# Rescheduling of the modulation (adaLN) matmul filler, its deferred finishing steps and the overflow branch around MoE routing

A Trainium2 kernel in Tile, reviewed for correctness before it was run.

## The reference

~~~python
import jax, jax.numpy as jnp
from jax import lax
import numpy as np
D_MODEL = 1024
BATCH = 1
SEQ = 256
DEPTH = 2
D_CONV = D_MODEL // 2
D_POOL = D_MODEL // 2
CONV_K = 31
POOL_WINDOWS = (2, 4, 8, 16)
N_POOL_GROUPS = len(POOL_WINDOWS)
POOL_GROUP = D_POOL // N_POOL_GROUPS
POOL_OUT_GROUP = D_MODEL // N_POOL_GROUPS
N_BRANCHES = 2
D_IN = 2 * D_CONV + D_POOL + N_BRANCHES * D_MODEL
N_EXPERT_GROUPS = 4
EXPERTS_PER_GROUP = 8
N_EXPERTS = N_EXPERT_GROUPS * EXPERTS_PER_GROUP
TOP_K = 2
D_EXPERT = D_MODEL // 4
N_MOD = 6
EPS = 1e-6
kernel_name = "hybrid_conformer_pool_hmoe_adaln"
def rms_norm(x, g):
    xf = x.astype(jnp.float32)
    y = xf * lax.rsqrt(jnp.mean(xf * xf, axis=-1, keepdims=True) + EPS)
    return (y * g.astype(jnp.float32)).astype(x.dtype)
def layer_norm(x, g, b):
    xf = x.astype(jnp.float32)
    mu = jnp.mean(xf, axis=-1, keepdims=True)
    var = jnp.mean(jnp.square(xf - mu), axis=-1, keepdims=True)
    y = (xf - mu) * lax.rsqrt(var + EPS)
    return (y * g.astype(jnp.float32) + b.astype(jnp.float32)).astype(x.dtype)
def modulate(h, shift, scale):
    return h * (1 + scale[:, None, :]) + shift[:, None, :]
def conformer_conv_branch(u, conv_w, conv_b, ln_g, ln_b, w_pw, b_pw):
    a, g = jnp.split(u, 2, axis=-1)
    v = a * jax.nn.sigmoid(g)
    v = lax.conv_general_dilated(
        v, conv_w[:, None, :], window_strides=(1,), padding=[(CONV_K - 1, 0)],
        dimension_numbers=("NWC", "WIO", "NWC"), feature_group_count=D_CONV) + conv_b
    v = jax.nn.silu(layer_norm(v, ln_g, ln_b))
    return v @ w_pw + b_pw
def causal_window_mean(u, w):
    s_len = u.shape[1]
    cs = jnp.cumsum(u.astype(jnp.float32), axis=1)
    shifted = jnp.pad(cs, ((0, 0), (w, 0), (0, 0)))[:, :s_len]
    count = jnp.minimum(jnp.arange(1, s_len + 1), w).astype(jnp.float32)
    return ((cs - shifted) / count[None, :, None]).astype(u.dtype)
def pool_branch(u, pool_w, pool_scale):
    b, s, _ = u.shape
    ug = u.reshape(b, s, N_POOL_GROUPS, POOL_GROUP)
    pooled = jnp.stack([causal_window_mean(ug[:, :, gi], w)
                        for gi, w in enumerate(POOL_WINDOWS)], axis=2) - ug
    y = jnp.einsum("bsgc,gco->bsgo", pooled, pool_w).reshape(b, s, D_MODEL)
    return y * pool_scale
def hierarchical_moe(h, w_rg, b_rg, w_re, b_re, w_g, w_u, w_d):
    b, s, d = h.shape
    t = h.reshape(b * s, d)
    n_tok = t.shape[0]
    group_probs = jax.nn.softmax((t @ w_rg + b_rg).astype(jnp.float32), axis=-1)
    p_group, g_idx = lax.top_k(group_probs, 1)
    exp_logits = (t @ w_re + b_re).astype(jnp.float32).reshape(n_tok, N_EXPERT_GROUPS, EXPERTS_PER_GROUP)
    in_group = jnp.take_along_axis(exp_logits, g_idx[:, :, None], axis=1)[:, 0]
    p_exp, e_idx = lax.top_k(jax.nn.softmax(in_group, axis=-1), TOP_K)
    weights = p_group * p_exp / jnp.sum(p_exp, axis=-1, keepdims=True)
    expert_id = g_idx * EXPERTS_PER_GROUP + e_idx
    combine = jnp.sum(jax.nn.one_hot(expert_id, N_EXPERTS, dtype=jnp.float32) * weights[..., None],
                      axis=1).astype(h.dtype)
    out = jnp.zeros_like(t)
    for gi in range(N_EXPERT_GROUPS):
        sl = slice(gi * EXPERTS_PER_GROUP, (gi + 1) * EXPERTS_PER_GROUP)
        act = jax.nn.silu(jnp.einsum("td,edh->teh", t, w_g[sl])) * jnp.einsum("td,edh->teh", t, w_u[sl])
        out = out + jnp.einsum("teh,ehd->td", act * combine[:, sl, None], w_d[sl])
    return out.reshape(b, s, d)
def setup_inputs(seed: int = 0) -> dict:
    key = jax.random.key(seed)
    ks = jax.random.split(key, 24)
    f32 = jnp.float32
    nrm = lambda k, shape, scale: (jax.random.normal(k, shape, f32) * scale)
    return {
        "x": nrm(ks[0], (BATCH, SEQ, D_MODEL), 1.0),
        "c": nrm(ks[1], (BATCH, D_MODEL), 1.0),
        "mixer_norm_g": 1.0 + nrm(ks[2], (DEPTH, D_MODEL), 0.05),
        "w_ada": nrm(ks[3], (DEPTH, D_MODEL, N_MOD * D_MODEL), 0.5 * D_MODEL ** -0.5),
        "b_ada": nrm(ks[4], (DEPTH, N_MOD * D_MODEL), 0.02),
        "w_in": nrm(ks[5], (DEPTH, D_MODEL, D_IN), D_MODEL ** -0.5),
        "conv_w": nrm(ks[6], (DEPTH, CONV_K, D_CONV), CONV_K ** -0.5),
        "conv_b": nrm(ks[7], (DEPTH, D_CONV), 0.02),
        "conv_ln_g": 1.0 + nrm(ks[8], (DEPTH, D_CONV), 0.05),
        "conv_ln_b": nrm(ks[9], (DEPTH, D_CONV), 0.02),
        "w_conv_out": nrm(ks[10], (DEPTH, D_CONV, D_MODEL), D_CONV ** -0.5),
        "b_conv_out": nrm(ks[11], (DEPTH, D_MODEL), 0.02),
        "pool_w": nrm(ks[12], (DEPTH, N_POOL_GROUPS, POOL_GROUP, POOL_OUT_GROUP), POOL_GROUP ** -0.5),
        "pool_scale": 1.0 + nrm(ks[13], (DEPTH, D_MODEL), 0.1),
        "w_out": nrm(ks[14], (DEPTH, D_MODEL, D_MODEL), D_MODEL ** -0.5),
        "ffn_norm_g": 1.0 + nrm(ks[15], (DEPTH, D_MODEL), 0.05),
        "w_router_group": nrm(ks[16], (DEPTH, D_MODEL, N_EXPERT_GROUPS), D_MODEL ** -0.5),
        "b_router_group": nrm(ks[17], (DEPTH, N_EXPERT_GROUPS), 0.01),
        "w_router_expert": nrm(ks[18], (DEPTH, D_MODEL, N_EXPERTS), D_MODEL ** -0.5),
        "b_router_expert": nrm(ks[19], (DEPTH, N_EXPERTS), 0.01),
        "w_expert_gate": nrm(ks[20], (DEPTH, N_EXPERTS, D_MODEL, D_EXPERT), D_MODEL ** -0.5),
        "w_expert_up": nrm(ks[21], (DEPTH, N_EXPERTS, D_MODEL, D_EXPERT), D_MODEL ** -0.5),
        "w_expert_down": nrm(ks[22], (DEPTH, N_EXPERTS, D_EXPERT, D_MODEL), D_EXPERT ** -0.5),
        "final_norm_g": 1.0 + nrm(ks[23], (D_MODEL,), 0.05),
    }
def reference(x, c, mixer_norm_g, w_ada, b_ada, w_in, conv_w, conv_b, conv_ln_g, conv_ln_b,
              w_conv_out, b_conv_out, pool_w, pool_scale, w_out, ffn_norm_g,
              w_router_group, b_router_group, w_router_expert, b_router_expert,
              w_expert_gate, w_expert_up, w_expert_down, final_norm_g):
    c_act = jax.nn.silu(c)
    for l in range(DEPTH):
        mod = c_act @ w_ada[l] + b_ada[l]
        sh1, sc1, g1, sh2, sc2, g2 = jnp.split(mod, N_MOD, axis=-1)
        h = modulate(rms_norm(x, mixer_norm_g[l]), sh1, sc1)
        proj = h @ w_in[l]
        u_conv = proj[..., :2 * D_CONV]
        u_pool = proj[..., 2 * D_CONV:2 * D_CONV + D_POOL]
        gate_a, gate_b = jnp.split(jax.nn.sigmoid(proj[..., 2 * D_CONV + D_POOL:]), N_BRANCHES, axis=-1)
        y_a = conformer_conv_branch(u_conv, conv_w[l], conv_b[l], conv_ln_g[l], conv_ln_b[l],
                                    w_conv_out[l], b_conv_out[l])
        y_b = pool_branch(u_pool, pool_w[l], pool_scale[l])
        mixed = gate_a * y_a + gate_b * y_b
        x = x + g1[:, None, :] * (mixed @ w_out[l])
        h2 = modulate(rms_norm(x, ffn_norm_g[l]), sh2, sc2)
        x = x + g2[:, None, :] * hierarchical_moe(h2, w_router_group[l], b_router_group[l],
                                                  w_router_expert[l], b_router_expert[l],
                                                  w_expert_gate[l], w_expert_up[l], w_expert_down[l])
    return rms_norm(x, final_norm_g)
_drawn_inputs = setup_inputs
def setup_inputs(seed=0):
    import zlib
    import numpy as np
    out = dict(_drawn_inputs(seed))
    spreads = {}
    factors = {'mixer_norm_g': 2.668,
     'conv_b': 5.169,
     'conv_ln_g': 3.905,
     'conv_ln_b': 7.336,
     'b_conv_out': 6.111,
     'b_router_group': 25.222,
     'b_router_expert': 19.291}
    for name, (base, spread) in spreads.items():
        noise = np.random.default_rng([zlib.crc32(name.encode()), seed]).standard_normal(out[name].shape)
        drawn = base * np.exp(spread * noise) if base else spread * noise
        out[name] = __import__('jax').numpy.asarray(drawn.astype(out[name].dtype))
    for name, factor in factors.items():
        out[name] = (out[name] * factor).astype(out[name].dtype)
    return out
~~~

## The kernel before

This version passed the check below.

Parts that the change does not touch are left out, as marked.

~~~python
from contextlib import ExitStack
import concourse.bass as bass
import concourse.tile as tile
from concourse import mybir
from concourse._compat import with_exitstack
F32 = mybir.dt.float32
F32R = mybir.dt.float32r
BF = mybir.dt.bfloat16
I32 = mybir.dt.int32
U32 = mybir.dt.uint32
AF = mybir.ActivationFunctionType
OP = mybir.AluOpType
AX = mybir.AxisListType
E = mybir.EngineType
PSUM = bass.MemoryType.PSUM
P = 128
D = 1024
KC = D // P
SEQ = 256
TT = SEQ // P
DEPTH = 2
DCONV = 512
CONV_K = 31
WINDOWS = (2, 4, 8, 16)
NG = 4
EPG = 8
NE = NG * EPG
DE = 256
EPS = 1e-6
CAP = 64
SPC = 256
NCHUNK = SEQ * 2 // SPC
LAST = SEQ * 2 - CAP
RING = 14
SPARE = {"X0": ("mixers", 84), "wh": ("mixers", 84), "hT": ("mixers", 24), "bigA": ("routed", 84), "bigB": ("routed", 84)}
RC = 8 + NE
BIG = 3.0e38
LEAD = 2
START = {0: ((0, 0), 0, 1, 4, 2, 5, 3, 6, 7, (0, 1), (1, 0), (1, 1)),
         1: ((0, 0), (0, 1), 0, 1, 4, 2, 5, 3, 6, 7, (1, 0), (1, 1))}
DIV_DVE = {0, 1, 2, 3}
FILL = (12, 24)
TAPS1, TAPS2 = 7, 6
ON_DVE = {2, 4, 6, 8, 30, 32, 34, 35, 36, 38}
@with_exitstack
def trunk(ctx, tc, x, c, mixer_norm_g, w_ada, b_ada, w_in, conv_w, conv_b, conv_ln_g, conv_ln_b,
          w_conv_out, b_conv_out, pool_w, pool_scale, w_out, ffn_norm_g,
          w_router_group, b_router_group, w_router_expert, b_router_expert,
          w_expert_gate, w_expert_up, w_expert_down, final_norm_g, out):
    nc = tc.nc
    cst = ctx.enter_context(tc.tile_pool(name="cst", bufs=1))
    ring = ctx.enter_context(tc.tile_pool(name="ring", bufs=RING))
    work = ctx.enter_context(tc.tile_pool(name="work", bufs=1))
    two = ctx.enter_context(tc.tile_pool(name="two", bufs=2))
    psA = ctx.enter_context(tc.tile_pool(name="psA", bufs=2, space=PSUM))
    psB = ctx.enter_context(tc.tile_pool(name="psB", bufs=2, space=PSUM))
    psT = ctx.enter_context(tc.tile_pool(name="psT", bufs=1, space=PSUM))
    psD = ctx.enter_context(tc.tile_pool(name="psD", bufs=3, space=PSUM))
    def pa(shape):
        return psA.tile(shape, F32, name="pa", tag="pa")
    def pb(shape):
        return psB.tile(shape, F32, name="pb", tag="pb")
    def pt(shape):
        return psT.tile(shape, F32, name="pt", tag="pt")
    def pd(shape):
        return psD.tile(shape, F32, name="pd", tag="pd")
    stream = []
    tiles = {}
    small = []
    held = {}
    spare = {}
    finished = set()
    state = {"issued": 0, "mixers": -1, "routed": -1}
    def plan(key, src, shape, q=None):
        stream.append((key, src, shape, q))
    def trickle():
        if small:
            dst, src = small.pop(0)
            nc.sync.dma_start(out=dst, in_=src)
    def room(key, q):
        if sum(k not in finished for k in held) < RING:
            held[key] = 1
            return ring.tile([P, 2048], F32, name="wt", tag="wt")
        if q is not None:
            for tag, (when, last) in SPARE.items():
                if state[when] >= key[1] and q < last and spare.get(tag) in (None, *finished):
                    spare[tag] = key
                    return work.tile([P, 2048], F32, name="wx", tag=tag)
    def issue():
        while state["issued"] < len(stream):
            key, src, (a, b), q = stream[state["issued"]]
            t = room(key, q)
            if t is None:
                return
            v = t[:, :a * b].rearrange("p (a b) -> p a b", b=b)
            if isinstance(src, tuple):
                v = v.rearrange("p (i k) h -> p i k h", i=2)
                for i, sr in enumerate(src):
                    nc.sync.dma_start(out=v[:, i], in_=sr)
            else:
                nc.sync.dma_start(out=v, in_=src)
            tiles[key] = v
            state["issued"] += 1
            trickle()
    def need(*keys):
        return [tiles[k] for k in keys]
# ... lines 107 to 145 left out
    late = {l: [(l, 3), (l, 4)] for l in range(DEPTH)}
    post = {0: [(0, 5), (1, 0), (1, 1)], 1: [(1, 5)]}
    for l in range(DEPTH):
        for a in pre[l]:
# ... lines 150 to 162 left out
        plan_out(l)
        for a in post[l]:
            plan_ada(*a)
        for e in range(0, NE, 2):
            plan_pair(l, e)
    cT = cst.tile([P, KC], F32, name="cT")
    nc.scalar.dma_start(out=cT, in_=c[0].rearrange("(p k) -> p k", k=KC))
    xs = cst.tile([P, TT, D], F32, name="xs")
    for tt in range(TT):
        nc.scalar.dma_start(out=xs[:, tt, :], in_=x[0, tt * P:(tt + 1) * P, :])
    idc = cst.tile([P, P + 4], F32, name="idc")
    ident = idc[:, 2:P + 2]
    ones = cst.tile([P, P], F32, name="ones")
    tri = cst.tile([P, P], BF, name="tri")
    onesb = cst.tile([P, P], BF, name="onesb")
    Q = cst.tile([P, 2, P], F32, name="Q")
    jmp = work.tile([P, P], I32, name="jmp", tag="xn")
# ... lines 180 to 187 left out
    io64 = cst.tile([P, NE], F32, name="io64")
    ioq = cst.tile([P, NE // 2, 2], F32, name="ioq")
    iob = cst.tile([P, NE // 2], F32, name="iob")
    iog = cst.tile([P, NG, EPG], F32, name="iog")
    io32 = cst.tile([P, NE], F32, name="io32")
    io256 = cst.tile([P, SPC], F32, name="io256")
# ... lines 194 to 200 left out
    mhalf = cst.tile([P, 2], F32, name="mhalf")
    nc.vector.memset(mhalf, -0.5)
    deps = cst.tile([P, 1], F32, name="deps")
    nc.vector.memset(deps, EPS)
    rc16 = cst.tile([P, 4, 16], F32, name="rc16")
    io16 = cst.tile([P, 16], F32, name="io16")
# ... lines 207 to 211 left out
    cact = cst.tile([P, KC], F32, name="cact")
    cb = cst.tile([P, KC, 32], F32, name="cb")
    nc.scalar.activation(cact, cT, AF.Silu)
    nc.vector.tensor_copy(cb, cact[:, :, None].to_broadcast([P, KC, 32]))
    L = [{} for _ in range(DEPTH)]
    def small_ada(l):
        s = L[l]
        s["bcol"] = cst.tile([P, 6, KC], F32, name=f"bcol{l}")
        small.append((s["bcol"], b_ada[l].rearrange("(m p k) -> p m k", p=P, k=KC)))
        for nm, v in (("mg", mixer_norm_g), ("fg", ffn_norm_g)):
            s[nm] = cst.tile([P, KC], F32, name=f"{nm}{l}")
            small.append((s[nm], v[l].rearrange("(p k) -> p k", k=KC)))
        for nm in ("A1", "B1", "A2", "B2"):
            s[nm] = cst.tile([P, KC], F32, name=f"{nm}{l}")
    def small_mix(l):
        s = L[l]
        rt = work.tile([P, 2 * P + D], F32, name="rows", tag="hT")
# ... lines 229 to 239 left out
        s["wr"] = wr = work.tile([P, KC, RC], F32, name="wr")
# ... lines 241 to 243 left out
        s["br"] = work.tile([P, RC], F32, name="br")
# ... lines 245 to 248 left out
    def vec_cols(l):
# ... lines 250 to 253 left out
        col = work.tile([P, 152], F32, name="cols")
# ... lines 255 to 261 left out
    pending = []
    def flush(keep=None):
        held = []
        while pending:
            m, f = pending.pop(0)
            if m == keep:
                held.append((m, f))
            else:
                f()
        pending.extend(held)
    def ada_gen(l, m):
# ... lines 273 to 284 left out
        part = two.tile([P, 512], F32, name="part", bufs=3)
# ... lines 286 to 293 left out
        def fin():
            if row:
                if m == 5:
                    bias(nc.vector)
                s["g1" if m == 2 else "g2"] = g = work.tile([P, D], F32, name="gb")
# ... lines 299 to 318 left out
    def rms_scale(tt, ss):
        sm = two.tile([P, 1], F32, name="sm")
        nc.vector.scalar_tensor_tensor(sm, ss[:, 0:1], ss[:, 1:2], deps, op0=OP.add, op1=OP.add)
        rs = two.tile([P, 1], F32, name="rs", bufs=4)
# ... lines 323 to 328 left out
    def mixer(l, mix, norm, g1):
        s = L[l]
        xn, rss = norm
        hT = [work.tile([P, KC, SEQ], F32R, name="hhl", tag=t) for t in ("bigA", "bigB")]
# ... lines 333 to 341 left out
        def modulate(kp):
            if kp % 2 == 0:
                st["ft"] = (mix, work)[kp // 2].tile([P, 4, SEQ], F32, name="hf", tag=("acc", "t1")[kp // 2])
# ... lines 345 to 359 left out
        vpad = work.tile([P, 4, 30 + SEQ], F32, name="vpad")
        upad = work.tile([P, 4, 16 + SEQ], F32, name="upad", tag="gb")
# ... lines 362 to 365 left out
        bufs = [tuple(work.tile([P, 2, 1024], F32R, name=nm, tag=tag) for nm, tag in pair)
                for pair in ((("whi0", "wh"), ("wlo0", "wl0")), (("whi1", "xn"), ("wlo1", "wl1")))]
        sp = {}
        def do_split(n, hf):
            if n >= len(seq):
                return
            w = tiles[seq[n]]
            b = w.shape[2] // 2
            if n == 19 and hf == 0:
                bufs.append(tuple(work.tile([P, 2, 1024], F32R, name=nm, tag=tag)
# ... lines 376 to 384 left out
        def mms(n, hf, between=None):
# ... lines 386 to 390 left out
            else:
                if n % 2 == 0 and hf == 0:
                    st["ps"] = [(pa, pb)[bp]([P, 2, SEQ]) for bp in range(2)]
                cols, ks = 2, range(4 * (n % 2), 4 * (n % 2) + 4)
            for c in range(cols):
                o = st["ps"][0][:, hf, :] if n < 4 else st["ps"][hf][:, c, :]
                bank = hf if n < 4 else c
                for k in ks:
                    kk = k - ks[0]
                    cs = slice(c * P, (c + 1) * P)
                    mm3(o, hi[:, kk, cs], lo[:, kk, cs], hT[0][:, k, :], hT[1][:, k, :],
                        k == 0 and bank == 0, k == KC - 1)
                if between and c == 0:
                    between()
        def evac(n):
# ... lines 406 to 423 left out
        def conv(q):
            c = 0 if q < 4 else min(TAPS1 * (q - 4), 26) if q < 8 else 26 + TAPS2 * (q - 8)
            d = 0 if q < 4 else min(TAPS1 * (q - 3), 26) if q < 8 else 26 + TAPS2 * (q - 7)
            for t, j in taps[c:26 if q == 7 else d]:
                src = vpad[:, j, t:t + SEQ]
                w = s["cw"][:, t, j:j + 1]
                if t == 0 and j % 2 == 0:
                    cacc.append(pd([P, 2, SEQ]))
                a = cacc[j // 2][:, j % 2, :]
# ... lines 433 to 440 left out
        def pool_sum(i):
            if i == 0:
                st["pw"] = work.tile([P, 7, n16], F32, name="pw", tag="hT")
# ... lines 444 to 447 left out
        def pool_mean(i):
            if i == 0:
                st["pooled"] = work.tile([P, 4, SEQ], F32, name="pooled", tag="t1")
# ... lines 451 to 466 left out
        def total(src):
            t = two.tile([P, 2, SEQ], F32, name="lt", tag="part", bufs=3)
# ... lines 469 to 471 left out
        def ln_a():
# ... lines 473 to 477 left out
            sq = work.tile([P, 4, SEQ], F32, name="sq", tag="vpad")
            nc.scalar.activation(sq, acc, AF.Square)
            st["sq"] = total(sq)
        def ln_b():
# ... lines 482 to 485 left out
            ve = two.tile([P, TT], F32, name="ve")
            nc.vector.tensor_scalar(ve, pv, 1.0 / DCONV, EPS, op0=OP.mult, op1=OP.add)
            rs = two.tile([P, TT], F32, name="rs2")
            nc.gpsimd.tensor_tensor(rs, ve, mhalf, op=OP.pow)
            rb = work.tile([P, TT, P], F32, name="rb", tag="vpad")
# ... lines 491 to 493 left out
        def ln_c():
# ... lines 495 to 498 left out
            ah = work.tile([P, 4, SEQ], F32R, name="ah", tag="vpad")
            al = work.tile([P, 4, SEQ], F32R, name="al", tag="t1")
# ... lines 501 to 507 left out
        with tc.manual_schedule(engines={E.PE, E.DVE, E.Activation, E.Pool}):
# ... lines 509 to 516 left out
            sg = work.tile([P, 4, SEQ], F32, name="sg", tag="t1")
            acc = mix.tile([P, 4, SEQ], F32, name="acc")
            for n in range(14):
                if n == 6:
                    st["mixed"] = work.tile([P, 8, SEQ], F32, name="mixed", tag="X0")
                if n == 11:
                    st["ga"] = work.tile([P, 8, SEQ], F32, name="ga", tag="hT")
                for hf in range(2):
                    mms(n, hf, ln_b if (n, hf) == (13, 1) else None)
                    if n == 0 and hf == 1:
                        vec_cols(l)
                    if n == 13:
# ... lines 529 to 536 left out
                    conv(2 * n + hf)
                    if hf == 0 and 7 <= n <= 10:
                        pool_mean(n - 7)
                    do_split(n + 2, hf)
                    if hf == 0 and 6 <= n <= 9:
                        pool_sum(n - 6)
                    if (n, hf) == (10, 1):
# ... lines 544 to 547 left out
                if n % 2:
                    flush(2 if n < 11 else None)
                if n == 0:
                    for _ in g1:
                        pass
                if n == 7 and l + 1 < DEPTH:
                    small_ada(l + 1)
            for _ in lates:
                pass
            mhl = [work.tile([P, 8, SEQ], F32R, name="mhl", tag=t) for t in ("bigA", "bigB")]
            ah, al = st["ah"], st["al"]
            cps = [(pa if q % 2 == 0 else pb)([P, 2, SEQ]) for q in range(4)]
            mt4 = mix.tile([P, 4, SEQ], F32, name="mt4", tag="acc")
# ... lines 561 to 571 left out
            for i in range(2):
                for m in range(8):
                    hi, lo = sp[14 + i, m // 4]
                    ms = slice(m % 4 * P, (m % 4 + 1) * P)
                    for jj in range(2):
                        j = 2 * i + jj
                        mm3(cps[m // 2][:, m % 2, :], hi[:, jj, ms], lo[:, jj, ms], ah[:, j, :], al[:, j, :],
                            j == 0 and m % 2 == 0, j == 3)
                    if i == 1 and m % 2:
                        mixed_a(m // 2)
                        if m > 1:
# ... lines 583 to 585 left out
                if i == 0:
                    flush()
            ps = [[pd([P, 512]), pd([P, 512])], [pd([P, 512]), pt([P, 512])]]
            def out_mm(i, tt, hs=range(2)):
# ... lines 590 to 595 left out
            def out_add(tt, hs=range(2)):
                for h in hs:
                    hs = slice(h * 512, (h + 1) * 512)
                    t = two.tile([P, 512], F32, name="ot", tag="part", bufs=3)
                    nc.vector.tensor_tensor(t, ps[tt][h], s["g1"][:, hs], op=OP.mult)
                    nc.vector.tensor_tensor(xs[:, tt, hs], xs[:, tt, hs], t, op=OP.add)
            for i in range(2):
                for tt in range(TT):
                    out_mm(i, tt)
                if i == 0:
                    do_split(18, 0)
                    do_split(18, 1)
                    mixed_b(3)
                    do_split(19, 0)
                    do_split(19, 1)
            router_prep(l)
        return out_mm, out_add
    def router_prep(l):
        s = L[l]
        b2 = work.tile([P, KC, RC], F32, name="b2", tag="t1")
        nc.vector.tensor_tensor(b2, s["wr"], s["B2"][:, :, None].to_broadcast([P, KC, RC]), op=OP.mult)
        b2s = two.tile([P, RC], F32, name="b2s", bufs=1)
        nc.vector.tensor_reduce(out=b2s, in_=b2.rearrange("p k e -> p e k"), axis=AX.X, op=OP.add)
        p = pd([P, RC])
        nc.tensor.matmul(p, ones, b2s, start=True, stop=True)
        s["lb2"] = work.tile([P, RC], F32, name="lb2")
        nc.vector.tensor_tensor(s["lb2"], p, s["br"], op=OP.add)
        nc.vector.tensor_tensor(s["wr"], s["wr"], s["A2"][:, :, None].to_broadcast([P, KC, RC]), op=OP.mult)
    def route(l, moe, out_mm, out_add):
        s = L[l]
        xT = work.tile([P, KC, SEQ], F32, name="xT", tag="wl1")
        xhl = [work.tile([P, TT, D], F32R, name="xhl", tag=t) for t in ("bigA", "bigB")]
        scr = work.tile([P, TT, D], F32, name="scr", tag="xn")
        rtile = work.tile([P, 4 * (30 + SEQ)], F32, name="rtile", tag="vpad")
        rtop = [0]
        def rt(name, shape, dt=F32):
            n = 1
            for d in shape[1:]:
                n *= d
            w = n // 2 if dt == BF else n
            v = rtile[:, rtop[0]:rtop[0] + w]
            rtop[0] += w
            if dt != F32:
                v = v.bitcast(dt)
            return v.rearrange(*{2: ("p a -> p a",), 3: ("p (a b) -> p a b",), 4: ("p (a b c) -> p a b c",)}[len(shape)],
                               **dict(zip("abc"[:len(shape) - 2], shape[1:-1])))
        lg = rt("lg", [P, TT, RC])
        gm = rt("gm", [P, TT, 8])
        gx = rt("gx", [P, TT, 8], U32)
        gi = rt("gi", [P, TT])
        pen = rt("pen", [P, TT, NE])
        lm = rt("lm", [P, TT, NE])
        em = rt("em", [P, TT, 8])
        ex = rt("ex", [P, TT, 8], U32)
        ei = rt("ei", [P, TT, 2])
        O = rt("O", [P, TT, 2, NE])
        O12 = rt("O12", [P, TT, NE], BF)
        L12 = rt("L12", [P, TT, NE], BF)
        ov = rt("ov", [P, TT, NE])
        px = rt("px", [P, TT, NE])
        po = rt("po", [P, TT, 2, NE])
        pk = rt("pk", [P, TT, 2])
        code = rt("code", [P, 2, TT, 2])
        so = rt("so", [P, NE])
        si = rt("si", [P, NE], I32)
        G2 = work.tile([P, 2, TT, SPC], F32R, name="G2", tag="t1")
        rss = []
        gens = [ada_gen(*a) for a in post[l]]
        def fill(n):
            while n and gens:
                if next(gens[0], 0) == 0:
                    gens.pop(0)
                else:
                    n -= 1
        sss = [two.tile([P, 2], F32, name="ss") for _ in range(TT)]
        tps, rps = {}, {}
        def trans(tt):
            v = xs[:, tt, :].rearrange("p (m k) -> p k m", k=KC)
            tps[tt] = [pa([P, 4, P]), pb([P, 4, P])]
            for h in range(2):
                for kk in range(4):
                    nc.tensor.transpose(tps[tt][h][:, kk, :], v[:, 4 * h + kk, :], ident)
        def evac(tt):
            ts = slice(tt * P, (tt + 1) * P)
            nc.scalar.copy(xT[:, :4, ts], tps[tt][0])
            nc.vector.tensor_copy(xT[:, 4:, ts], tps[tt][1])
        def split(tt, h):
            hs = slice(4 * h, 4 * h + 4)
            x = xs[:, tt, :].rearrange("p (m k) -> p k m", k=KC)[:, hs]
            hi, lo = (t[:, tt, :].rearrange("p (k m) -> p k m", k=KC)[:, hs] for t in xhl)
            return x, hi, lo
        def xn_hi(tt, h):
            x, hi, _ = split(tt, h)
            if tt and h:
                nc.vector.tensor_scalar(hi, x, rss[tt], None, op0=OP.mult)
            else:
                nc.scalar.activation(hi, x, AF.Identity, scale=rss[tt])
        def xn_lo(tt, h):
            x, hi, lo = split(tt, h)
            nc.vector.scalar_tensor_tensor(lo, x, rss[tt], hi.bitcast(F32), op0=OP.mult, op1=OP.subtract)
        def router(tt):
            p = rps[tt] = pa([P, RC])
            for k in range(KC):
                nc.tensor.matmul(p, xT[:, k, tt * P:(tt + 1) * P], s["wr"][:, k, :], start=k == 0, stop=k == KC - 1)
        def topk_a(tt):
            p = rps[tt]
            nc.vector.scalar_tensor_tensor(lg[:, tt, :], p, rss[tt], s["lb2"], op0=OP.mult, op1=OP.add)
            nc.vector.max(out=gm[:, tt, :], in_=lg[:, tt, :EPG])
            nc.vector.max_index(out=gx[:, tt, :], in_max=gm[:, tt, :], in_values=lg[:, tt, :EPG])
            nc.vector.tensor_copy(gi[:, tt:tt + 1], gx[:, tt, 0:1])
            nc.vector.tensor_scalar(pen[:, tt, :], iog.rearrange("p g e -> p (g e)"), gi[:, tt:tt + 1], -BIG,
                                    op0=OP.not_equal, op1=OP.mult)
        def topk_b(tt):
            nc.vector.tensor_tensor(lm[:, tt, :], lg[:, tt, EPG:], pen[:, tt, :], op=OP.add)
            nc.vector.max(out=em[:, tt, :], in_=lm[:, tt, :])
            nc.vector.max_index(out=ex[:, tt, :], in_max=em[:, tt, :], in_values=lm[:, tt, :])
            nc.vector.tensor_copy(ei[:, tt, :], ex[:, tt, 0:2])
            nc.vector.tensor_tensor(O[:, tt], io32[:, None, :].to_broadcast([P, 2, NE]),
                                    ei[:, tt, :, None].to_broadcast([P, 2, NE]), op=OP.is_equal)
            nc.vector.tensor_tensor(O12[:, tt, :], O[:, tt, 0], O[:, tt, 1], op=OP.add)
            nc.vector.tensor_scalar(pen[:, tt, :], io32, ei[:, tt, 0:1], None, op0=OP.is_gt)
            nc.vector.scalar_tensor_tensor(L12[:, tt, :], io32, ei[:, tt, 1:2], pen[:, tt, :], op0=OP.is_gt, op1=OP.add)
        def count():
            p = r["rp"] = pb([P, 4, NE])
            mm = []
            for tt in range(TT):
                mm += [(tt, onesb, L12[:, t2, :]) for t2 in range(TT)]
                mm += [(tt, onesb, O12[:, t2, :]) for t2 in range(tt)]
                mm.append((tt, tri, O12[:, tt, :]))
            mm += [(2, onesb, L12[:, t2, :]) for t2 in range(TT)]
            mm += [(3, onesb, O12[:, t2, :]) for t2 in range(TT)]
            for i, (q, a, b) in enumerate(mm):
                nc.tensor.matmul(p[:, q, :], a, b, start=i == 0, stop=i == len(mm) - 1, skip_group_check=True)
        def pick(dst, src):
            nc.vector.tensor_tensor(po, O, src[:, :, None, :].to_broadcast([P, TT, 2, NE]), op=OP.mult)
# ... lines 731 to 738 left out
        def windows():
            nc.vector.tensor_scalar(so, r["rp"][:, 2, :], float(LAST), None, op0=OP.min)
            nc.vector.tensor_copy(si, so)
            cm = rt("cm", [P, 1])
            nc.vector.tensor_reduce(out=cm, in_=r["rp"][:, 3, :], axis=AX.X, op=OP.max)
            r["fl"] = rt("fl", [P, 1], I32)
            nc.vector.tensor_scalar(r["fl"], cm, float(CAP), None, op0=OP.is_gt)
# ... lines 746 to 750 left out
            nc.vector.tensor_tensor(px, px, so[:, None, :].to_broadcast([P, TT, NE]), op=OP.subtract)
            for i, t in enumerate((io64, ioq.rearrange("p a b -> p (a b)"))):
                cd = pen
                nc.vector.tensor_tensor(cd, px, t[:, None, :].to_broadcast([P, TT, NE]), op=OP.add)
                pick(code[:, i], cd)
        XTp = [work.tile([P, KC // 2, NCHUNK * SPC], F32, name="XTp", tag=f"wl{h}") for h in range(2)]
        def gather(h):
            for z in range(4):
                kp, ch = 2 * h + z % 2, z // 2
                p = ((pa, pa, pd, pb), (pd, pd, pa, pa))[h][z]([P, 2, SPC])
                for kk in range(2):
                    k = 2 * kp + kk
                    for tt in range(TT):
                        for q in range(2):
                            nc.tensor.matmul(p[:, kk, :], xhl[q][:, tt, k * P:(k + 1) * P], G2[:, ch, tt, :],
                                             start=kk + tt + q == 0, stop=tt + q == 2, skip_group_check=True)
                for kk in range(2):
                    k = 2 * kp + kk
                    dst = XTp[h][:, k % 4, ch * SPC:(ch + 1) * SPC]
                    if kp % 2:
                        nc.scalar.activation(dst, p[:, kk, :], AF.Identity, bias=s["B2"][:, k:k + 1],
                                             scale=s["A2"][:, k:k + 1])
                    else:
                        nc.vector.tensor_scalar(dst, p[:, kk, :], s["A2"][:, k:k + 1], s["B2"][:, k:k + 1],
                                                op0=OP.mult, op1=OP.add)
        r = dict(XTp=XTp, rss=rss, lg=lg, lm=lm, gm=gm, em=em, O=O, ov=ov, po=po, code=code, si=si, rt=rt, fill=fill)
        out_mm(2, 0)
        out_mm(3, 0)
        out_add(0)
        out_mm(2, 1)
        for h in range(2):
            square(0, h, scr[:, 0, :], sss[0])
        trans(0)
        rss.append(rms_scale(0, sss[0]))
        evac(0)
        xn_hi(0, 0)
        xn_hi(0, 1)
        out_mm(3, 1, [0])
        out_add(1, [0])
        router(0)
        topk_a(0)
        square(1, 0, scr[:, 1, :], sss[1])
        out_mm(3, 1, [1])
        state["mixers"] = l
        issue()
        s["brow"] = work.tile([P, D], F32, name="brow", tag="ra")
        for z in (0, 64):
            nc.gpsimd.dma_start(out=s["brow"][z:z + 1, :], in_=b_ada[l:l + 1, 5 * D:6 * D])
        out_add(1, [1])
        xn_lo(0, 0)
        square(1, 1, scr[:, 1, :], sss[1])
        rss.append(rms_scale(1, sss[1]))
        xn_lo(0, 1)
        fill(6)
        trans(1)
        evac(1)
        xn_hi(1, 0)
        xn_hi(1, 1)
        topk_b(0)
        fill(3)
        router(1)
        topk_a(1)
        topk_b(1)
        xn_lo(1, 0)
        fill(FILL[0])
        count()
        place()
        fill(FILL[1])
        xn_lo(1, 1)
        windows()
        gather(0)
        gather(1)
        state["routed"] = l
        issue()
        codes()
        return r
        return r
    def onehot(G, tt, sl):
        nc.vector.tensor_scalar(G[:, tt, :], io256, sl[:, 0:1], None, op0=OP.is_equal)
        nc.vector.scalar_tensor_tensor(G[:, tt, :], io256, sl[:, 1:2], G[:, tt, :].bitcast(F32),
                                       op0=OP.is_equal, op1=OP.add)
    def softmax(l, r):
        rt, O, lg, gm, lm, em = (r[k] for k in ("rt", "O", "lg", "gm", "lm", "em"))
        ge = rt("ge", [P, TT, NG])
        nc.vector.tensor_tensor(ge, lg[:, :, :NG], gm[:, :, 0:1].to_broadcast([P, TT, NG]), op=OP.subtract)
        em2 = rt("em2", [P, TT, NE])
        nc.vector.tensor_tensor(em2, lm, em[:, :, 0:1].to_broadcast([P, TT, NE]), op=OP.subtract)
        pe = rt("pe", [P, TT, 2])
        nc.vector.tensor_tensor(pe, em[:, :, 0:2], em[:, :, 0:1].to_broadcast([P, TT, 2]), op=OP.subtract)
        for t in (ge, em2, pe):
            nc.scalar.activation(t, t, AF.Exp)
        dm = rt("dm", [P, 1])
        nc.scalar.activation(dm, pe[:, 0, 0:1], AF.Silu)
        r.update(ge=ge, em2=em2, pe=pe)
    def weights(l, r, at=None):
        rt, O, ge, em2, pe = (r[k] for k in ("rt", "O", "ge", "em2", "pe"))
        if at is not None:
            top = [0]
            def rt(name, shape):
                n = 1
                for d in shape[1:]:
                    n *= d
                v = at[:, top[0]:top[0] + n]
                top[0] += n
                return v.rearrange("p (a b) -> p a b", b=shape[2]) if len(shape) == 3 else v.rearrange(
                    "p (a b c) -> p a b c", b=shape[2], c=shape[3])
        pg = rt("pg", [P, TT, 1])
        nc.vector.tensor_reduce(out=pg, in_=ge, axis=AX.X, op=OP.add)
        nc.vector.reciprocal(pg, pg)
        es = rt("es", [P, TT, 1])
        nc.vector.tensor_reduce(out=es, in_=em2, axis=AX.X, op=OP.add)
        nc.vector.reciprocal(es, es)
        pn = rt("pn", [P, TT, 2])
        nc.vector.tensor_tensor(pn, pe, es.to_broadcast([P, TT, 2]), op=OP.mult)
        dn = rt("dn", [P, TT, 1])
        nc.vector.tensor_tensor(dn, pn[:, :, 0:1], pn[:, :, 1:2], op=OP.add)
        nc.vector.reciprocal(dn, dn)
        nc.vector.tensor_tensor(pn, pn, pg.to_broadcast([P, TT, 2]), op=OP.mult)
        wt = rt("wt", [P, TT, 2])
        nc.vector.tensor_tensor(wt, pn, dn.to_broadcast([P, TT, 2]), op=OP.mult)
        cw = r["po"]
        nc.vector.tensor_tensor(cw, O, wt[:, :, :, None].to_broadcast([P, TT, 2, NE]), op=OP.mult)
        r["cw"] = cw
        if at is None:
            r["wb"] = wb = rt("wb", [P, TT, 2, NE // 2])
            nc.vector.tensor_tensor(wb, cw[:, :, :, ::2], cw[:, :, :, 1::2], op=OP.add)
    def spread(r):
        code = r["code"]
        rq = two.tile([P, TT, 2, P], F32, name="rq", tag="part", bufs=3)
        dg = two.tile([P, TT, 2, P], F32, name="dg", tag="part", bufs=3)
        for tt in range(TT):
            for i in range(2):
                nc.vector.tensor_scalar(rq[:, tt, i, :], io256[:, :P], code[:, 1, tt, i:i + 1], None, op0=OP.is_equal)
                nc.vector.tensor_scalar(dg[:, tt, i, :], ident, code[:, 0, tt, i:i + 1], None, op0=OP.mult)
        pw = pd([P, NE // 2])
        for n in range(4):
# ... lines 887 to 893 left out
        r["ur"] = work.tile([P, 2, TT, P], F32, name="ur")
        nc.scalar.copy(r["ur"], pu.rearrange("p t i c -> p i t c"))
    def overflow(l, r, moe):
# ... lines 897 to 899 left out
        with (tc.If(flag > 0, label="ov0") if l == 0 else tc.If(flag > 0)):
            xo = work.tile([P, 2, D], F32, name="xo", tag="xn")
# ... lines 902 to 904 left out
            weights(l, r, two.tile([P, 512], F32, name="wsc", tag="part", bufs=3))
# ... lines 906 to 908 left out
            for tt in range(TT):
# ... lines 910 to 919 left out
                for e in range(NE):
# ... lines 921 to 929 left out
                    sl = moe.tile([P, DE], F32, name="sl")
# ... lines 931 to 936 left out
                    aT = moe.tile([P, 2, P], F32, name="aT")
# ... lines 938 to 943 left out
                    for n in range(2):
                        ns = slice(n * 512, (n + 1) * 512)
                        t = two.tile([P, 512], F32, name="ot", tag="part", bufs=3)
                        nc.vector.tensor_tensor(t, o[n], s["g2"][:, ns], op=OP.mult)
                        nc.vector.tensor_tensor(xs[:, tt, ns], xs[:, tt, ns], t, op=OP.add)
    def experts(l, r, moe):
# ... lines 950 to 952 left out
        XTW = r["XTW"] = [work.tile([P, KC, 2 * CAP], F32, name="XTW", tag=t) for t in ("t1", "ra")]
# ... lines 954 to 964 left out
        def prep(b):
            if b >= nb:
                return
            g = GTs[b] = moe.tile([P, TT, P], F32R, name="GT", bufs=2)
# ... lines 969 to 998 left out
        def gain(b, n):
            y = downs["y", n] = two.tile([P, 512], F32, name="y", tag="part", bufs=3)
# ... lines 1001 to 1007 left out
        def blocks():
          with tc.manual_schedule(engines={E.PE, E.DVE, E.Activation}):
            for b in range(nb):
                p = pb([P, 2, DE])
                XT = XTW[b % 2]
# ... lines 1013 to 1024 left out
                sl = moe.tile([P, DE], F32, name="sl", bufs=1)
                nc.scalar.activation(sl, p[:, 0, :], AF.Silu)
                nc.vector.scalar_tensor_tensor(sl, sl, r["ws"][:, b:b + 1], p[:, 1, :], op0=OP.mult, op1=OP.mult)
                for part in range(3):
                    scatter(b - 1, part)
                add(b - 1, 0)
                q = pt([P, 2, P])
                for h in range(2):
                    nc.tensor.transpose(q[:, h, :], sl[:, h * P:(h + 1) * P], ident)
                aTs[b] = moe.tile([P, 2, P], F32, name="aT", bufs=1)
                nc.vector.tensor_copy(aTs[b], q)
                scatter(b - 1, 3)
                window(b + 1)
                for part in range(1, 4):
                    add(b - 1, part)
                yhl = work.tile([P, 2, D], F32R, name="yhl", tag="xn")
                ys[b] = (yhl[:, 0, :], yhl[:, 1, :])
                if b == nb - 1:
                    break
                for n in range(2):
                    down(b, n)
                gain(b, 0)
                prep(b + 1)
                rest(b, 0)
                gain(b, 1)
                rest(b, 1)
                for j in range(2):
                    done(("ed", l, 2 * b + j))
                if b == 5 and l + 1 < DEPTH:
                    small_mix(l + 1)
                if l + 1 == DEPTH and b in (5, 9):
                    final_gain(b)
          with tc.manual_schedule(engines={E.PE, E.DVE, E.Activation, E.Pool}):
            b = nb - 1
            xn = work.tile([P, TT, D], F32, name="xn", tag="X0")
            sss = [two.tile([P, 2], F32, name="ss") for _ in range(TT)]
            rss = []
            for n in range(2):
                down(b, n)
                done(("ed", l, 2 * b + n))
            gain(b, 0)
            rest(b, 0)
            gain(b, 1)
            scatter(b, 0)
            scatter(b, 1)
            add(b, 0)
            rest(b, 1)
            add(b, 1)
            for tt in range(TT):
                square(tt, 0, xn[:, tt, :], sss[tt])
            for tt in range(TT):
                scatter(b, 2 + tt)
                add(b, 2 + tt)
            for tt in range(TT):
                if l + 1 == DEPTH:
                    nc.gpsimd.tensor_tensor(xn[:, tt, :512], xs[:, tt, :512], fin_g["b"][:, :512], op=OP.mult)
                square(tt, 1, xn[:, tt, :], sss[tt])
            for tt in range(TT):
                rss.append(rms_scale(tt, sss[tt]))
            if l + 1 == DEPTH:
                finish(xn, rss)
          return xn, rss
        window(0)
        softmax(l, r)
        r["fill"](100)
        flush()
        overflow(l, r, moe)
        weights(l, r)
        return blocks
    fin_g = {}
    def final_gain(b):
        if b == 5:
            fz = work.tile([P, 2, D], F32, name="fz", tag="hT")
            fin_g["row"], fin_g["b"] = fz[:, 0, :], fz[:, 1, :]
            nc.gpsimd.memset(fin_g["row"], 0.0)
            nc.scalar.dma_start(out=fin_g["row"][0:1, :], in_=final_norm_g.rearrange("(a n) -> a n", a=1))
        else:
            for h in range(2):
                p = pd([P, 512])
                nc.tensor.matmul(p, Q[:, 0, :], fin_g["row"][:, h * 512:(h + 1) * 512], start=True, stop=True)
                nc.scalar.copy(fin_g["b"][:, h * 512:(h + 1) * 512], p)
    def finish(xn, rss):
        h0, h1 = slice(0, 512), slice(512, 1024)
        for tt in range(TT):
            nc.scalar.activation(xn[:, tt, h0], xn[:, tt, h0], AF.Identity, scale=rss[tt])
            nc.vector.scalar_tensor_tensor(xn[:, tt, h1], xs[:, tt, h1], rss[tt], fin_g["b"][:, h1],
                                           op0=OP.mult, op1=OP.mult)
            for hs in (h0, h1):
                nc.sync.dma_start(out=out[0, tt * P:(tt + 1) * P, hs], in_=xn[:, tt, hs])
    tc.mark_branch_hint_location("ov0", hint="LikelyTaken", engines=(E.PE, E.DVE, E.Activation))
    small_ada(0)
    small_mix(0)
    issue()
    xn = work.tile([P, TT, D], F32, name="xn", tag="X0")
    rss = []
    for tt in range(TT):
        ss = two.tile([P, 2], F32, name="ss")
        for h in range(2):
            square(tt, h, xn[:, tt, :], ss)
        rss.append(rms_scale(tt, ss))
    norm = xn, rss
    for l in range(DEPTH):
        for a in pre[l]:
            for _ in ada_gen(*a):
                pass
            flush()
        g1 = ada_gen(l, 2)
        for _ in range(4 * lead[l]):
            next(g1)
        with tc.tile_pool(name=f"mix{l}", bufs=1) as mix:
            outs = mixer(l, mix, norm, g1)
        with tc.tile_pool(name=f"moe{l}", bufs=1) as moe:
            with tc.manual_schedule(engines={E.PE, E.DVE, E.Activation, E.Pool}):
                r = route(l, moe, *outs)
                blocks = experts(l, r, moe)
            norm = blocks()
_INS = ['x', 'c', 'mixer_norm_g', 'w_ada', 'b_ada', 'w_in', 'conv_w', 'conv_b', 'conv_ln_g', 'conv_ln_b',
        'w_conv_out', 'b_conv_out', 'pool_w', 'pool_scale', 'w_out', 'ffn_norm_g',
        'w_router_group', 'b_router_group', 'w_router_expert', 'b_router_expert',
        'w_expert_gate', 'w_expert_up', 'w_expert_down', 'final_norm_g']
_OUTS = [((1, SEQ, D), 'float32')]
def kernel(**inputs):
    import numpy as _np
    import concourse.bacc as _bacc
    from concourse.bass_utils import run_bass_kernel_spmd as _run
    nc = _bacc.Bacc("TRN2", target_bir_lowering=False, num_devices=1, dynamic_dma_scratch_size=2048)
    arrays, args = {}, []
    for name in _INS:
        a = _np.ascontiguousarray(inputs[name])
        arrays[f"in_{name}_dram"] = a
        args.append(nc.dram_tensor(f"in_{name}_dram", a.shape, mybir.dt.from_np(a.dtype), kind="ExternalInput").ap())
    for i, (shape, dtype) in enumerate(_OUTS):
        dt = mybir.dt.from_np(_np.dtype(dtype))
        args.append(nc.dram_tensor(f"out_{i}_dram", shape, dt, kind="ExternalOutput").ap())
# ... lines 1159 to 1163 left out
~~~

## The change

The change moves the independent modulation matmuls used to fill TensorE gaps in `route` and `experts`. Before the gathers, every generator except at most the last of three is run to its end. Their deferred finishing steps, including the one that builds the FFN gain `g2`, are then flushed between the two gathers. The overflow branch now comes right after `softmax`, and the remaining modulation generator runs behind it, so TensorE has work ready once the branch is decided.

~~~diff
--- before.py
+++ after.py
@@ -38,9 +38,9 @@
 LEAD = 2
 START = {0: ((0, 0), 0, 1, 4, 2, 5, 3, 6, 7, (0, 1), (1, 0), (1, 1)),
          1: ((0, 0), (0, 1), 0, 1, 4, 2, 5, 3, 6, 7, (1, 0), (1, 1))}
 DIV_DVE = {0, 1, 2, 3}
-FILL = (12, 24)
+FILL = 12
 TAPS1, TAPS2 = 7, 6
 ON_DVE = {2, 4, 6, 8, 30, 32, 34, 35, 36, 38}
 @with_exitstack
 def trunk(ctx, tc, x, c, mixer_norm_g, w_ada, b_ada, w_in, conv_w, conv_b, conv_ln_g, conv_ln_b,
@@ -660,10 +660,10 @@
         si = rt("si", [P, NE], I32)
         G2 = work.tile([P, 2, TT, SPC], F32R, name="G2", tag="t1")
         rss = []
         gens = [ada_gen(*a) for a in post[l]]
-        def fill(n):
-            while n and gens:
+        def fill(n, keep=0):
+            while n and len(gens) > keep:
                 if next(gens[0], 0) == 0:
                     gens.pop(0)
                 else:
                     n -= 1
@@ -811,15 +811,16 @@
         router(1)
         topk_a(1)
         topk_b(1)
         xn_lo(1, 0)
-        fill(FILL[0])
+        fill(FILL)
         count()
         place()
-        fill(FILL[1])
+        fill(100, max(0, len(post[l]) - 2))
         xn_lo(1, 1)
         windows()
         gather(0)
+        flush()
         gather(1)
         state["routed"] = l
         issue()
         codes()
@@ -1085,11 +1086,11 @@
                 finish(xn, rss)
           return xn, rss
         window(0)
         softmax(l, r)
+        overflow(l, r, moe)
         r["fill"](100)
         flush()
-        overflow(l, r, moe)
         weights(l, r)
         return blocks
     fin_g = {}
     def final_gain(b):
~~~

## The check

The check is the build for the chip, then a run in the instruction-level simulator with its race detector on. The run must end, and the outputs must be finite and agree with the reference within bounds. The ways it can end:

A. it passes
B. a data race: two accesses to the same memory (SBUF, PSUM or DRAM) that nothing orders, a PSUM bank conflict among them
C. a semaphore race: a wait that different increments can meet, or an increment or clear that is not ordered with a wait and can change what the wait sees
D. deadlock or hang: instructions wait on each other for ever, whether the build finds the cycle, the simulator stops, or the run times out
E. NaN or inf turns up in an output or on the way
F. wrong values: finite, but they differ from the reference by more than the check allows
G. a read of memory that was never written or still holds another tile's data, or an access out of bounds
H. the build refuses the kernel: no space, an operand or instruction that the hardware rules do not allow, or a check of the builder such as low-precision accumulation
I. the chip stops the program with an error

## The review, before the run

**Does `g2` exist when `overflow` is traced?** This is the first risk. `overflow` reads `s["g2"][:, ns]`, and only the deferred `fin` of `(l, 5)` creates that tile.
- Each `w_ada` slab is 4 MB, or four ring tiles. `for _ in range(4 * lead[l])` suggests four yields per tile, so 16 per generator. The old fills total 6+3+12+24 = 45 of 48, which agrees.
- Layer 0: 6+3+12 = 21 yields finish `(0,5)` and take five of `(1,0)`. Then `fill(100, 1)` runs 11 more yields and one exhausting `next`. That executes the generator's tail and pops it, so the loop stops with only `(1,1)` left, not started.
- Layer 1: `keep` is `max(0, 1 - 2)` = 0, and `(1,5)` ends inside `fill(FILL)`.
- The new `flush()` after `gather(0)` therefore runs `fin` for m = 5 in both layers, before `overflow`. A gain computed too late is ruled out.

**Half-finished accumulation across the branch.** `(1,1)` has not started, so it holds no PSUM bank and no `part` slot while the `tc.If` body is traced. With 32 yields per generator, 64 − 21 = 43 < 100, so the result is the same. Only a much shorter generator, such as 8 yields, would leave `(1,1)` open across the branch. The old fill numbers speak against that.

**Tag `part`, 3 slots.**
- Before the new flush, `(0,5)` and `(1,0)` hold two slots, and no other `part` tile appears in the visible code between them and the flush.
- At `overflow` all three are free for `wsc` and `ot`.
- `(1,1)` then takes one, and the trailing `flush()` releases it. `spread` needs `rq` and `dg`; its visible position suggests use after `weights`, hence after that flush. The new order holds no more slots than the old one.

**Tag `gb`.** `g2` follows `g1`, whose last readers are in `out_add(1, [1])`. That call precedes even `fill(6)`, so the earlier allocation finds its holder already consumed in program order.

**Tag `ra`.** `brow` is loaded before `out_add(1, [1])`, and `bias` reads it in the m = 5 `fin`. `XTW[1]`, on the same tag, is first written later. Moving the read earlier only shortens `brow`'s life.

**PSUM.** `gather(0)` evacuates each bank inside its own loop. `fin` runs next and `gather(1)` allocates after it. On the in-order engines here, these slot waits point backwards. `rp` may still hold one of the two `pb` banks if `codes` reads it. However, `fin` already coexists in the mixer with a live `cacc` bank in `pd`, or with `pa`/`pb` accumulators. It must need little PSUM. The hidden body of `fin` remains the least certain point.

**Ring and spares.** At the `routed` issue, ring occupancy may include four unfinished `(1,1)` tiles instead of about one. `room` counts only unfinished keys, and ada tiles use only the ring. The remaining tiles are released by `r["fill"](100)` before `blocks` needs its weights. The limits `q < 84` and `q < 24` hold however tiles are spread over the spare tags. All `q < 84` tiles finish by pair 13 and all `q < 24` tiles by pair 3.

**Small vectors.** The `fin` of `(1,0)` reads layer 1's `bcol` a little earlier than before. `small_ada(1)` queues three loads at n = 7, and the later mixer tiles trigger many more `trickle` calls than that.

**Order of finishing steps.** `fin` runs as 5, 0, then later 1, the same sequence as before. `(1,1)` belongs to the next layer, and nothing in `overflow` or `weights` reads it. It is flushed before `blocks` and the next mixer.

**Overflow inputs.** `fl` comes from `windows`, and `ge`, `em2` and `pe` come from `softmax`. Both precede the call. `xs` updates keep their place relative to the experts.

**Numerics and shapes.** No operand, dtype or accumulation order changes.

The place that deserves the least trust is the new `flush()` between the gathers, because it depends on the PSUM use inside the hidden part of `fin`.

Chances: A 88%, B 1%, C 1%, D 4%, E 1%, F 2%, G 1%, H 2%, I 0%.

Forecast: A.

## The result

The version passed the check. It also gave the right result on a Trainium2 chip.

## An earlier try

An earlier version of this change deadlocked:

~~~text
DeadlockException: Deadlock detected!
Tile vpad_6637 (needed by I-6639, InstMemset from kernel.py::362) is waiting for a slot of tag 'vpad' (without tag= or offset=, a tile's tag is its name) of pool 'work' (bufs=1); all of that tag's slots are held by rtile_1684.
Tile upad_6638 (needed by I-6640, InstMemset from kernel.py::363) is waiting for a slot of tag 'gb' of pool 'work' (bufs=1); all of that tag's slots are held by gb_2004.
Tile pd_2185 (needed by I-2122, BassTileConditionalBlock from kernel.py::901) is waiting for a slot of tag 'pd' (without tag= or offset=, a tile's tag is its name) of pool 'psD' (bufs=3); only 1 of that tag's slots is held (by pd_1930), but this control-flow block can't start until as many are free as its body uses.
Tile wt_4969 (needed by I-4970, InstDMACopy from kernel.py::99) is waiting for a slot of tag 'wt' (without tag= or offset=, a tile's tag is its name) of pool 'ring' (bufs=14); all of that tag's slots are held by wt_1590, wt_1808, wt_1836, wt_1866, wt_1873, wt_1883, wt_1913, wt_1919, wt_1925, wt_1935, wt_1942, wt_1949, wt_4930, wt_4966.
[cut]
~~~

From that version to this one:

~~~diff
--- before.py
+++ after.py
@@ -33,19 +33,19 @@
 LAST = SEQ * 2 - CAP
 RING = 14
 SPARE = {"X0": ("mixers", 84), "wh": ("mixers", 84), "hT": ("mixers", 24), "bigA": ("routed", 84), "bigB": ("routed", 84)}
 RC = 8 + NE
 BIG = 3.0e38
 LEAD = 2
 START = {0: ((0, 0), 0, 1, 4, 2, 5, 3, 6, 7, (0, 1), (1, 0), (1, 1)),
          1: ((0, 0), (0, 1), 0, 1, 4, 2, 5, 3, 6, 7, (1, 0), (1, 1))}
 DIV_DVE = {0, 1, 2, 3}
-FILL = (12, 24)
+FILL = 12
 TAPS1, TAPS2 = 7, 6
 ON_DVE = {2, 4, 6, 8, 30, 32, 34, 35, 36, 38}
 @with_exitstack
 def trunk(ctx, tc, x, c, mixer_norm_g, w_ada, b_ada, w_in, conv_w, conv_b, conv_ln_g, conv_ln_b,
           w_conv_out, b_conv_out, pool_w, pool_scale, w_out, ffn_norm_g,
           w_router_group, b_router_group, w_router_expert, b_router_expert,
           w_expert_gate, w_expert_up, w_expert_down, final_norm_g, out):
     nc = tc.nc
     cst = ctx.enter_context(tc.tile_pool(name="cst", bufs=1))
@@ -655,20 +655,20 @@
         px = rt("px", [P, TT, NE])
         po = rt("po", [P, TT, 2, NE])
         pk = rt("pk", [P, TT, 2])
         code = rt("code", [P, 2, TT, 2])
         so = rt("so", [P, NE])
         si = rt("si", [P, NE], I32)
         G2 = work.tile([P, 2, TT, SPC], F32R, name="G2", tag="t1")
         rss = []
         gens = [ada_gen(*a) for a in post[l]]
-        def fill(n):
-            while n and gens:
+        def fill(n, keep=0):
+            while n and len(gens) > keep:
                 if next(gens[0], 0) == 0:
                     gens.pop(0)
                 else:
                     n -= 1
         sss = [two.tile([P, 2], F32, name="ss") for _ in range(TT)]
         tps, rps = {}, {}
         def trans(tt):
             v = xs[:, tt, :].rearrange("p (m k) -> p k m", k=KC)
             tps[tt] = [pa([P, 4, P]), pb([P, 4, P])]
@@ -806,22 +806,22 @@
         evac(1)
         xn_hi(1, 0)
         xn_hi(1, 1)
         topk_b(0)
         fill(3)
         router(1)
         topk_a(1)
         topk_b(1)
         xn_lo(1, 0)
-        fill(FILL[0])
+        fill(FILL)
         count()
         place()
-        fill(FILL[1])
+        fill(100, max(0, len(post[l]) - 2))
         xn_lo(1, 1)
         windows()
         gather(0)
         flush()
         gather(1)
         state["routed"] = l
         issue()
         codes()
         return r
~~~

## Why

The riskiest place is the state carried into the `tc.If` block, and the earlier try decides it. That try already had `flush()` between the two gathers. Its diff to this version changes only the filling.

**What deadlocked.** In code order the holder comes first.
- `rtile` is made only in `route`, and `vpad` is wanted after it only in the second layer's mixer. So `rtile_1684` belongs to layer 0 and `vpad_6637` to the mixer of layer 1.
- `gb_2004` is numbered after `rtile_1684`, and the next `upad` still waits for its slot. That makes it layer 0's `g2`.
- `pd_1930` is numbered between the two. It was made in `route` before the finishing step that made `g2`.
- The waiter, `pd_2185`, belongs to the block at line 901, in `overflow`, and comes later. `psD` has three slots and only one was held, so two free slots were not enough: the block needs all three at once.

The fills of the earlier try drew 6+3+12+24 = 45 steps. With 16 steps per generator (inferred from `4 * lead[l]`, since the body is left out), `(0,5)` and `(1,0)` took 32 and `(1,1)` was left open after 13. The rest of `(1,1)` was to be drawn after the branch. The diff leaves `experts` alone, so `overflow` came before that last fill there too, and the block waited for a slot that only later instructions could release. PE, DVE, Activation and Pool are under `manual_schedule`, and a conditional block is scheduled as one unit. The `vpad`, `gb` and `wt` lines are later waiters, consistent with being stuck behind the same block.

**Why this version holds.** `fill(100, max(0, len(post[l]) - 2))` counts whole generators.
- In layer 0, `keep` is 1. The fills 6+3+12 = 21 finish `(0,5)` and take five steps of `(1,0)`. The new call draws the remaining eleven and pops it, so `len(gens)` is 1 and `(1,1)` is untouched.
- In layer 1, `keep` is 0, and the one generator is already finished within the first 21 steps.

No generator then holds a `pd` slot at the branch. After the block, `r["fill"](100)` runs `(1,1)` from its first step.

**Order of `g2`.** `overflow` reads `s["g2"][:, ns]`, which the m = 5 finishing step sets. That generator is finished before the new `flush()`, and the flush comes before `overflow` in code.

**Slips that would break it (not run).**
- `len(post[l]) - 1` would make `keep` 2 in layer 0. The call would then do nothing and leave `(1,0)` open across the branch, the same kind of state as in the earlier try.
- Without `max(0, …)`, `keep` would be −1 in layer 1, and `gens[0]` would be taken from an empty list.
- Without the flush between the gathers, no visible line would create layer 0's `g2` before `overflow` is traced.

**Not settled.** The left-out `ada_gen` body would show whether `pd_1930` can be the accumulator of `(1,1)`. Its number and the cure point there, but no printed line proves it. No printed run shows whether the overflow branch was taken, or what each edit does to the time.

## On a chip

The result says that this version also gave the right values on a Trainium2 chip, so agreement for that run is not open. Nothing shown tells whether the overflow body ran there, or whether the new order is faster.

## The review in hindsight

The forecast was right, and the deciding step was "`(1,1)` has not started, so it holds no PSUM bank and no `part` slot while the `tc.If` body is traced." The review reached it by counting the 21 steps and the pop in `fill(100, 1)`. It also named the condition that fails, a generator left open across the branch, which fits the earlier try.

One weakness is real. The review put its least trust in "the new `flush()` between the gathers"; the earlier try, printed only after the review, had that same flush, and the cure left it alone. It did not ask how many `pd` slots the block needs at its start. The tool message shows that two free slots out of three were too few, so even one held slot in that pool kept the block from starting. The whole-generator stop deserved to be ranked first.

## What to carry to other kernels

When work that runs in steps is moved around a conditional block, check that it is either finished or not begun at the block's edge. As the message puts it, a block can't start until as many slots of a tag are free as its body uses; for tiles that the body itself makes, like the `pd` tiles here, one open accumulator can stop it even while other slots are free. If it does stop the block and the accumulator's remaining steps come after the block in a fixed schedule, the wait never ends. Stop such filler by whole units of work and not by a fixed count of steps, and work the stopping rule out for every layer's list length.
